# Moving half of the seven-product weight sums in the down projection from the Vector engine to GpSimd

A Trainium2 kernel in raw Bass, reviewed for correctness before it was run.

## The reference

~~~python
import jax, jax.numpy as jnp
from jax import lax
import numpy as np
D_MODEL = 2048
BATCH = 1
SEQ = 256
DEPTH = 2
CHUNK = 64
N_MIXERS = 2
N_LAYERS_A = (DEPTH + 1) // 2
N_LAYERS_B = DEPTH // 2
FOX_HEADS = 16
FOX_HEAD_DIM = D_MODEL // FOX_HEADS
FOX_QKV = FOX_HEADS * FOX_HEAD_DIM
FOX_IN = 3 * FOX_QKV + FOX_HEADS
FOX_Q_BLOCK = 128
FOX_FORGET_BIAS = 3.0
SWA_Q_HEADS = 32
SWA_KV_HEADS = 4
SWA_HEAD_DIM = D_MODEL // SWA_Q_HEADS
SWA_Q = SWA_Q_HEADS * SWA_HEAD_DIM
SWA_KV = SWA_KV_HEADS * SWA_HEAD_DIM
SWA_IN = SWA_Q + 2 * SWA_KV
SWA_WINDOW = 128
SWA_WIN_CHUNKS = SWA_WINDOW // CHUNK
ROPE_THETA = 10000.0
D_FF = 11 * D_MODEL // 4
CONV_WIDTH = 3
EPS = 1e-6
kernel_name = "fox_swa_sink_convglu_hybrid"
def rms_norm(x, g):
    xf = x.astype(jnp.float32)
    y = xf * lax.rsqrt(jnp.mean(xf * xf, axis=-1, keepdims=True) + EPS)
    return (y * g.astype(jnp.float32)).astype(x.dtype)
def rope(x, pos):
    d = x.shape[-1]
    half = d // 2
    inv_freq = ROPE_THETA ** (-jnp.arange(half, dtype=jnp.float32) / half)
    ang = pos.astype(jnp.float32)[:, None] * inv_freq[None, :]
    cos = jnp.cos(ang)[:, None, :]
    sin = jnp.sin(ang)[:, None, :]
    xf = x.astype(jnp.float32)
    x1, x2 = xf[..., :half], xf[..., half:]
    return jnp.concatenate([x1 * cos - x2 * sin, x2 * cos + x1 * sin], axis=-1).astype(x.dtype)
def forgetting_attention(q, k, v, log_f):
    b, s, h, d = q.shape
    nqb = s // FOX_Q_BLOCK
    scale = d ** -0.5
    c = jnp.cumsum(log_f, axis=1)
    c_k = c.transpose(0, 2, 1)[:, :, None, :]
    k_pos = jnp.arange(s)
    q_blocks = q.reshape(b, nqb, FOX_Q_BLOCK, h, d).transpose(1, 0, 2, 3, 4)
    c_blocks = c.reshape(b, nqb, FOX_Q_BLOCK, h).transpose(1, 0, 3, 2)
    q_pos = k_pos.reshape(nqb, FOX_Q_BLOCK)
    def one_block(args):
        qi, ci, pi = args
        logits = jnp.einsum('bqhd,bkhd->bhqk', qi, k).astype(jnp.float32) * scale
        logits = logits + (ci[..., None] - c_k)
        causal = pi[:, None] >= k_pos[None, :]
        logits = jnp.where(causal, logits, -jnp.inf)
        p = jax.nn.softmax(logits, axis=-1).astype(v.dtype)
        return jnp.einsum('bhqk,bkhd->bqhd', p, v)
    out = lax.map(one_block, (q_blocks, c_blocks, q_pos))
    return out.transpose(1, 0, 2, 3, 4).reshape(b, s, h, d)
def shift_chunks(xc, n):
    if n == 0:
        return xc
    nc = xc.shape[1]
    return jnp.pad(xc, ((0, 0), (n, 0), (0, 0), (0, 0), (0, 0)))[:, :nc]
def sliding_window_sink_attention(q, k, v, sinks):
    b, s, hq, d = q.shape
    hkv = k.shape[2]
    g = hq // hkv
    nc = s // CHUNK
    scale = d ** -0.5
    qc = q.reshape(b, nc, CHUNK, hkv, g, d)
    kc = k.reshape(b, nc, CHUNK, hkv, d)
    vc = v.reshape(b, nc, CHUNK, hkv, d)
    kw = jnp.concatenate([shift_chunks(kc, n) for n in range(SWA_WIN_CHUNKS - 1, -1, -1)], axis=2)
    vw = jnp.concatenate([shift_chunks(vc, n) for n in range(SWA_WIN_CHUNKS - 1, -1, -1)], axis=2)
    logits = jnp.einsum('bcqkgd,bcjkd->bckgqj', qc, kw).astype(jnp.float32) * scale
    lag = SWA_WIN_CHUNKS - 1 - jnp.arange(SWA_WIN_CHUNKS * CHUNK) // CHUNK
    valid = jnp.arange(nc)[:, None] >= lag[None, :]
    logits = jnp.where(valid[None, :, None, None, None, :], logits, -jnp.inf)
    sink = sinks.astype(jnp.float32).reshape(hkv, g)[None, None, :, :, None, None]
    m = jnp.maximum(jnp.max(logits, axis=-1, keepdims=True), sink)
    p = jnp.exp(logits - m)
    denom = jnp.sum(p, axis=-1, keepdims=True) + jnp.exp(sink - m)
    p = (p / denom).astype(v.dtype)
    out = jnp.einsum('bckgqj,bcjkd->bcqkgd', p, vw)
    return out.reshape(b, s, hq, d)
def fox_mixer(h, w_in, f_bias, q_g, k_g, w_out):
    b, s, _ = h.shape
    proj = h @ w_in
    q, k, v, f = jnp.split(proj, [FOX_QKV, 2 * FOX_QKV, 3 * FOX_QKV], axis=-1)
    q = rms_norm(q.reshape(b, s, FOX_HEADS, FOX_HEAD_DIM), q_g)
    k = rms_norm(k.reshape(b, s, FOX_HEADS, FOX_HEAD_DIM), k_g)
    v = v.reshape(b, s, FOX_HEADS, FOX_HEAD_DIM)
    log_f = jax.nn.log_sigmoid((f + f_bias).astype(jnp.float32))
    o = forgetting_attention(q, k, v, log_f)
    return o.reshape(b, s, FOX_QKV) @ w_out
def swa_mixer(h, w_in, q_g, k_g, sinks, w_out):
    b, s, _ = h.shape
    pos = jnp.arange(s)
    proj = h @ w_in
    q, k, v = jnp.split(proj, [SWA_Q, SWA_Q + SWA_KV], axis=-1)
    q = rope(rms_norm(q.reshape(b, s, SWA_Q_HEADS, SWA_HEAD_DIM), q_g), pos)
    k = rope(rms_norm(k.reshape(b, s, SWA_KV_HEADS, SWA_HEAD_DIM), k_g), pos)
    v = v.reshape(b, s, SWA_KV_HEADS, SWA_HEAD_DIM)
    o = sliding_window_sink_attention(q, k, v, sinks)
    return o.reshape(b, s, SWA_Q) @ w_out
def causal_depthwise_conv(x, w, bias):
    width = w.shape[0]
    s = x.shape[1]
    xp = jnp.pad(x, ((0, 0), (width - 1, 0), (0, 0)))
    y = bias
    for j in range(width):
        y = y + xp[:, j:j + s] * w[j]
    return y
def conv_glu_ffn(h, w_up, conv_w, conv_b, w_down):
    gu = h @ w_up
    gate, up = jnp.split(gu, 2, axis=-1)
    gate = causal_depthwise_conv(gate, conv_w, conv_b)
    return (jax.nn.silu(gate) * up) @ w_down
def setup_inputs(seed: int = 0) -> dict:
    key = jax.random.key(seed)
    ks = jax.random.split(key, 17)
    def normal(k, shape, scale):
        return jax.random.normal(k, shape, jnp.float32) * scale
    out_scale = (2 * DEPTH) ** -0.5
    return {
        "x": normal(ks[0], (BATCH, SEQ, D_MODEL), 1.0),
        "attn_norm": 1.0 + normal(ks[1], (DEPTH, D_MODEL), 0.1),
        "ffn_norm": 1.0 + normal(ks[2], (DEPTH, D_MODEL), 0.1),
        "fox_w_in": normal(ks[3], (N_LAYERS_A, D_MODEL, FOX_IN), D_MODEL ** -0.5),
        "fox_f_bias": FOX_FORGET_BIAS + normal(ks[4], (N_LAYERS_A, FOX_HEADS), 0.5),
        "fox_q_norm": 1.0 + normal(ks[5], (N_LAYERS_A, FOX_HEAD_DIM), 0.1),
        "fox_k_norm": 1.0 + normal(ks[6], (N_LAYERS_A, FOX_HEAD_DIM), 0.1),
        "fox_w_out": normal(ks[7], (N_LAYERS_A, FOX_QKV, D_MODEL), FOX_QKV ** -0.5 * out_scale),
        "swa_w_in": normal(ks[8], (N_LAYERS_B, D_MODEL, SWA_IN), D_MODEL ** -0.5),
        "swa_q_norm": 1.0 + normal(ks[9], (N_LAYERS_B, SWA_HEAD_DIM), 0.1),
        "swa_k_norm": 1.0 + normal(ks[10], (N_LAYERS_B, SWA_HEAD_DIM), 0.1),
        "swa_sinks": normal(ks[11], (N_LAYERS_B, SWA_Q_HEADS), 0.5),
        "swa_w_out": normal(ks[12], (N_LAYERS_B, SWA_Q, D_MODEL), SWA_Q ** -0.5 * out_scale),
        "ffn_w_up": normal(ks[13], (DEPTH, D_MODEL, 2 * D_FF), D_MODEL ** -0.5),
        "ffn_conv_w": normal(ks[14], (DEPTH, CONV_WIDTH, D_FF), CONV_WIDTH ** -0.5),
        "ffn_conv_b": normal(ks[15], (DEPTH, D_FF), 0.02),
        "ffn_w_down": normal(ks[16], (DEPTH, D_FF, D_MODEL), D_FF ** -0.5 * out_scale),
    }
def reference(x, attn_norm, ffn_norm, fox_w_in, fox_f_bias, fox_q_norm, fox_k_norm,
              fox_w_out, swa_w_in, swa_q_norm, swa_k_norm, swa_sinks, swa_w_out,
              ffn_w_up, ffn_conv_w, ffn_conv_b, ffn_w_down):
    for i in range(DEPTH):
        slot = i // N_MIXERS
        h = rms_norm(x, attn_norm[i])
        if i % N_MIXERS == 0:
            x = x + fox_mixer(h, fox_w_in[slot], fox_f_bias[slot], fox_q_norm[slot],
                              fox_k_norm[slot], fox_w_out[slot])
        else:
            x = x + swa_mixer(h, swa_w_in[slot], swa_q_norm[slot], swa_k_norm[slot],
                              swa_sinks[slot], swa_w_out[slot])
        h = rms_norm(x, ffn_norm[i])
        x = x + conv_glu_ffn(h, ffn_w_up[i], ffn_conv_w[i], ffn_conv_b[i], ffn_w_down[i])
    return x
_drawn_inputs = setup_inputs
def setup_inputs(seed=0):
    import zlib
    import numpy as np
    out = dict(_drawn_inputs(seed))
    spreads = {}
    factors = {'fox_q_norm': 3.259,
     'fox_k_norm': 3.726,
     'swa_q_norm': 7.133,
     'swa_k_norm': 7.045,
     'swa_sinks': 8.0,
     'ffn_conv_b': 6.973}
    for name, (base, spread) in spreads.items():
        noise = np.random.default_rng([zlib.crc32(name.encode()), seed]).standard_normal(out[name].shape)
        drawn = base * np.exp(spread * noise) if base else spread * noise
        out[name] = __import__('jax').numpy.asarray(drawn.astype(out[name].dtype))
    for name, factor in factors.items():
        out[name] = (out[name] * factor).astype(out[name].dtype)
    return out
~~~

## The kernel before

This version passed the check below.

Parts that the change does not touch are left out, as marked.

~~~python
from contextlib import ExitStack
import numpy as np
import concourse.bass as bass
from concourse import mybir
F32 = mybir.dt.float32
F32R = mybir.dt.float32r
ACT = mybir.ActivationFunctionType
ALU = mybir.AluOpType
AX_X = mybir.AxisListType.X
P = 128
D = 2048
T = 256
TT = T // P
KT = D // P
FF = 11 * D // 4
FT = FF // P
LAYERS = 2
EPS = 1e-6
FOX_H, FOX_D = 16, 128
FOX_GROUPS = FOX_H // 4
SWA_H, SWA_KV, SWA_D = 32, 4, 64
SWA_GROUPS = SWA_H // 4
CHUNK = 64
NEG = -1e30
WARM = 11
FILL = 4
RAW = 4
UNIT = 1024
GROUP4 = 8
DOWN_UNITS = FT // 2
UP_GROUPS = FF // 512
OUT_UNITS = KT * D // UNIT
U_FOX = 0
F_AT = 8
U_FOX_OUT = U_FOX + 24 * FOX_GROUPS + 2
U_FFN = [U_FOX_OUT + OUT_UNITS, 0]
U_SWA = U_FFN[0] + 2 * GROUP4 * UP_GROUPS + 4 * DOWN_UNITS
SWA_CHUNKS = 5
U_SWA_OUT = U_SWA + 8 * SWA_CHUNKS
U_FFN[1] = U_SWA_OUT + OUT_UNITS
U_END = U_FFN[1] + 2 * GROUP4 * UP_GROUPS + 4 * DOWN_UNITS
SEVEN = 6
SEVEN_K = [2 * s for s in range(SEVEN)]
PLAIN_K = [k for k in range(DOWN_UNITS) if k not in SEVEN_K]
def down_order():
# ... lines 46 to 55 left out
    plain(0, 8)
    for s in range(SEVEN):
        seven(0, s)
        if s < SEVEN - 1:
            plain(0, 1)
    rest(0, len(left[0]))
    rest(1, 2)
    for s in range(SEVEN):
        seven(1, s)
        plain(1, 1)
# ... lines 66 to 68 left out
DOWN_ORDER = down_order()
FIRST_OF = [min(i for i, s in enumerate(DOWN_ORDER) if s[:2] == ("d", g)) for g in range(4)]
LAST_OF = [max(i for i, s in enumerate(DOWN_ORDER) if s[:2] == ("d", g)) for g in range(4)]
LAST_SEVEN = [max(i for i, s in enumerate(DOWN_ORDER) if s[:2] == ("t", c)) for c in range(2)]
# ... lines 73 to 89 left out
def trunk(nc, x, attn_norm, ffn_norm, fox_w_in, fox_f_bias, fox_q_norm, fox_k_norm, fox_w_out,
# ... lines 91 to 94 left out
    c_rows = nc.dram_tensor("c_rows", (FOX_H, T), F32, kind="Internal").ap()
    with ExitStack() as ctx:
        def sem(name):
            return ctx.enter_context(nc.semaphore(name))
# ... lines 99 to 107 left out
        xk = sb("xk", [P, TT, D])
        raw = [sb(f"raw{s}", [P, UNIT]) for s in range(RAW)]
        whi = [sb(f"whi{s}", [P, UNIT], F32R) for s in range(RAW)]
        wlo = [sb(f"wlo{s}", [P, UNIT], F32R) for s in range(RAW)]
# ... lines 112 to 129 left out
        gbuf = sb("gbuf", [P, 4, T + 2])
        xs = sb("xs", [P, SEVEN, 3, 2, P], F32R, at=hs_at)
        tsum_at = hs_at + SEVEN * 3 * 2 * P * 4
        tsum = sb("tsum", [P, 4, 512], at=tsum_at)
        thi = sb("thi", [P, 4, 512], F32R, at=tsum_at + 8192)
        tlo = sb("tlo", [P, 4, 512], F32R, at=tsum_at + 16384)
        xf = sb("xf", [P, SEVEN, 2, T], at=tsum_at)
        xc = sb("xc", [P, SEVEN, 4, P], at=tsum_at + SEVEN * 2 * T * 4)
        assert tsum_at + 24576 <= place[0]
        place[0] += -place[0] % 512
        region = place[0]
        gs = sb("gs", [P, UP_GROUPS, 4, 2, T], F32R, at=region)
        inr = [region]
        place[0] = region + FT * 2 * T * 4
# ... lines 144 to 202 left out
        ps = ctx.enter_context(nc.psum_tensor("ps", [P, 8, 512], F32))
        w_land = [sem(f"w_land{s}") for s in range(RAW)]
        x_land = [sem(f"x_land{q}") for q in range(4)]
        i_land = sem("i_land")
# ... lines 207 to 259 left out
        v_sink = sem("v_sink")
        s_s = sem("s_s")
        s_mx = sem("s_mx")
        s_nm = sem("s_nm")
        s_sd = sem("s_sd")
        s_ex = sem("s_ex")
        s_l = sem("s_l")
        s_rl = sem("s_rl")
        s_pn = sem("s_pn")
        s_pt = sem("s_pt")
        s_ptc = sem("s_ptc")
        s_pv = sem("s_pv")
        s_oh = sem("s_oh")
        s_ol = sem("s_ol")
        a_v = sem("a_v")
        p_s = sem("p_s")
        v_mx = sem("v_mx")
        v_nm = sem("v_nm")
        v_pn = sem("v_pn")
        a_ex = sem("a_ex")
        v_rl = sem("v_rl")
        p_pt = sem("p_pt")
        a_pt = sem("a_pt")
        p_pv = sem("p_pv")
        a_oh = sem("a_oh")
        v_ol = sem("v_ol")
        a_g = sem("a_g")
        v_gate = sem("v_gate")
        v_gr = sem("v_gr")
        v_yr = sem("v_yr")
        v_tap = sem("v_tap")
        a_silu = sem("a_silu")
        a_u = sem("a_u")
        v_up = sem("v_up")
        v_gu = sem("v_gu")
        a_gh = sem("a_gh")
        v_glo = sem("v_glo")
        p_half = sem("p_half")
        v_out = sem("v_out")
        v_xf = sem("v_xf")
        v_xc = sem("v_xc")
        a_xh = sem("a_xh")
        v_xs = sem("v_xs")
        v_t = sem("v_t")
        a_th = sem("a_th")
        v_tl = sem("v_tl")
        a_ev = sem("a_ev")
        v_e = sem("v_e")
        def rows(w, k0, kk, c0, cc):
            return w[k0 * P:(k0 + kk) * P, c0:c0 + cc].rearrange("(k p) c -> p k c", p=P)
        fox_in, swa_in = fox_w_in[0], swa_w_in[0]
        fox_cols = [0, D, 2 * D]
        F0 = 3 * D + FOX_H - P
        OUT_EARLY = 4
        SWA_OUT_EARLY = 12
        FOX_ORDER = [(g, j) for g in range(4) for j in range(8)]
        SWA_ORDER = [(g, j) for js in ((0, 1, 2, 3, 4), (5,), (6, 7)) for g in (0, 1) for j in js] + FOX_ORDER[16:]
        def fox_unit(i):
            return U_FOX + (i if i < F_AT else i + 2)
        def x_after(n, g):
            return 4 * (n - 1) + g + 1
        def fox_plan():
            steps = []
            for p in range(FOX_GROUPS + 1):
                h, a, m = 4 * p, 4 * (p - 1), 2 * p
                front = {7: [("sq", m), ("rd", m), ("qn", m)], 15: [("sq", m + 1), ("rd", m + 1), ("qn", m + 1)]}
                new = {7: [("ln", m)],
                       9 if p == 0 else 10: [("qt", 2 * m), ("qe", 2 * m)],
                       15: [("ln", m + 1)],
                       16: [("bm", p)],
                       17: [(kind, 2 * m + e) for kind in ("qt", "qe") for e in (2, 3)],
                       18: [("S", h), ("S", h + 1), ("mx", h), ("mx", h + 1)],
                       19: [("ex", h), ("ex", h + 1)],
                       20: [("S", h + 2), ("S", h + 3), ("pn", h), ("pn", h + 1), ("mx", h + 2), ("mx", h + 3)],
                       21: [("ex", h + 2), ("ex", h + 3)],
                       22: [("pn", h + 2), ("pn", h + 3)],
                       23: [("PT", h), ("PT", h + 1), ("evac_f", p)]}
                new[10] = new.get(10, []) + [("qt", 2 * m + 1), ("qe", 2 * m + 1)]
                if p:
                    new[10] = [(kind, 2 * m + e) for kind in ("qt", "qe") for e in (0, 1)]
                old = {1: [("PT", a + 2), ("PT", a + 3), ("PV", a), ("PV", a + 1), ("oh", a), ("oh", a + 1)],
                       3: [("PV", a + 2), ("PV", a + 3), ("oh", a + 2), ("oh", a + 3)]}
                first = {0: [("xt", 0, 1), ("prep", 0, 3), ("ss", 0, 2)], 1: [("xt", 0, 2), ("ss", 0, 3)], 3: [("xt", 0, 3)],
                         4: [("tab", 0)], 5: [("sum", 0)], 6: [("rcol", 0)],
                         7: [("unit", U_FOX + F_AT, "f", 0, 0), ("unit", U_FOX + F_AT + 1, "f", 0, 1)],
                         8: [("gain", 0), ("stats", 0)], 10: [("f1", 0)], 11: [("f2", 0)], 12: [("send", 0)], 14: [("spread", 0)]}
                for i in range(24 if p < FOX_GROUPS else OUT_EARLY):
                    if p < FOX_GROUPS:
                        steps += front.get(i, [])
# ... lines 349 to 403 left out
        def down_plan(layer):
            base, n, steps = U_FFN[layer] + 16 * UP_GROUPS, 2 * layer + 2, []
            for i, (kind, g, k) in enumerate(DOWN_ORDER):
                u = base + i
                steps += {1: [("xf", layer)], 4: [("xc", layer)], 7: [("xs", layer)]}.get(i, [])
# ... lines 409 to 423 left out
            return steps
        def seven_no(layer, c, k):
            return 2 * SEVEN * layer + SEVEN * c + SEVEN_K.index(k)
        def seven_kind(u):
            for layer in range(LAYERS):
                i = u - U_FFN[layer] - 16 * UP_GROUPS
                if 0 <= i < 4 * DOWN_UNITS and DOWN_ORDER[i][0] != "d":
                    return DOWN_ORDER[i][0], seven_no(layer, *DOWN_ORDER[i][1:])
            return None, None
        def head_bank(h):
# ... lines 434 to 462 left out
        GAIN = (0, 2, 1, 3)
        block = ctx.enter_context(nc.Block())
        @block.sync
        def _(sp):
            def load(u, src, slot):
                n = src.shape[1]
                if not isinstance(u, int) or u >= RAW:
                    sp.wait_ge(lo_ready, u - RAW + 1)
                sp.dma_start(raw[slot][:, :].rearrange("p (k c) -> p k c", k=n), src)\
                    .then_inc(w_land[slot], 16)
            def fox_load(p, i):
                u = fox_unit(24 * p + i)
                load(u, rows(fox_in, 2 * (i % 8), 2, fox_cols[i // 8] + 512 * p, 512), u % RAW)
            for q, units in enumerate(((0, 1), (2, 3), (4,), (5,))):
                for t in range(TT):
                    c = slice(512 * q, 512 * q + 512)
# ... lines 479 to 486 left out
            for p in range(FOX_GROUPS):
                for j in range(24):
                    if p == 0 and j < 6:
                        continue
                    if p == 0 and j == F_AT:
                        for i in range(2):
# ... lines 493 to 504 left out
            for n in range(OUT_UNITS):
                load(U_FOX_OUT + n, rows(fox_w_out[0], 2 * (n % 8), 2, 512 * (n // 8), 512), (U_FOX_OUT + n) % RAW)
            def ffn_loads(layer):
                base = U_FFN[layer]
                with sp.Fori(0, UP_GROUPS) as i:
                    for j in range(16):
                        w = ffn_w_up[layer].rearrange("(k p) (h g c) -> p k h g c", p=P, h=2, c=512)
                        k0 = 2 * (j % 8)
                        load(base + 16 * i + j, w[:, k0:k0 + 2, j // 8, i, :], (base + j) % RAW)
                base += 16 * UP_GROUPS
                for i, (kind, g, k) in enumerate(DOWN_ORDER):
                    col = {"d": g, "s": 2 * g, "t": 2 * g + 1}[kind]
                    load(base + i, rows(ffn_w_down[layer], 2 * k, 2, 512 * col, 512), (base + i) % RAW)
            ffn_loads(0)
            sp.wait_ge(unit_done, U_SWA - 8)
            sp.dma_start(swa_tab[:, :, :, :].rearrange("p a t d -> p (a t d)"), consts[:, col["cos"][0]:col["sin"][1]]).then_inc(s_land, 16)
            for n in range(8 * SWA_CHUNKS):
                c0 = 512 * (n // 8 - 1) if n >= 8 else D
                load(U_SWA + n, rows(swa_in, 2 * (n % 8), 2, c0, 512), (U_SWA + n) % RAW)
            for n, (g, j) in enumerate(SWA_ORDER):
                load(U_SWA_OUT + n, rows(swa_w_out[0], 2 * j, 2, 512 * g, 512), (U_SWA_OUT + n) % RAW)
            ffn_loads(1)
            for q in range(4):
                if q < 3:
                    sp.wait_ge(v_x, x_after(4, q))
                for t in range(TT):
                    if q == 3:
                        sp.wait_ge(v_out, t + 1)
                    c = slice(512 * q, 512 * q + 512)
                    sp.dma_start(out[0, t * P:(t + 1) * P, c], xk[:, t, c]).then_inc(o_land, 16)
            sp.wait_ge(o_land, 8 * 16)
        @block.scalar
        def _(act):
            cs = lambda name: consts[:, col[name][0]:col[name][1]]
            act.preload_act_table_set("natural_log_exp_and_others")
            act.dma_start(ident[:, :], cs("ident")).then_inc(i_land, 16)
            act.dma_start(grow[:, 0:2, :], attn_norm.rearrange("l (k p) -> k l p", p=P)).then_inc(g_land, 16)
            def conv_hi(u, slot):
                act.wait_ge(w_land[slot], 16 * (u // RAW + 1))
                if u >= RAW:
                    act.wait_ge(unit_done, u - RAW + 1)
                kind, m = seven_kind(u)
                if kind == "t":
                    act.activation(whi[slot][:, 512:1024], raw[slot][:, 512:1024], ACT.Copy).then_inc(hi_ready, 1)
                    act.wait_ge(v_t, 4 * m + 4)
                    if m:
                        act.wait_ge(v_tl, m)
                    act.activation(thi[:, :, :], tsum[:, :, :], ACT.Copy).then_inc(a_th, 1)
                    return
                act.activation(whi[slot][:, :], raw[slot][:, :], ACT.Copy).then_inc(hi_ready, 1)
            def conv_hi_loop(layer, first, step, i, j):
                u0 = first + j
                act.wait_ge(w_land[u0 % RAW], (step // RAW * 16) * i + 16 * (u0 // RAW + 1))
                act.wait_ge(up_hi, step * i + (step * UP_GROUPS * layer + j + 1))
                act.activation(whi[u0 % RAW][:, :], raw[u0 % RAW][:, :], ACT.Copy).then_inc(hi_ready, 1)
            def square_x(n, g):
                c = slice(512 * g, 512 * g + 512)
                if n:
                    act.wait_ge(v_x, x_after(n, g))
                else:
                    act.wait_ge(x_land[g], TT * 16)
                if 4 * n + g:
                    act.wait_ge(a_ss, 4 * n + g)
                if n == 1:
                    act.wait_ge(f_rd, 2 * FOX_GROUPS)
                for t in range(TT):
                    last = act.activation(sqj[:, t, :], xk[:, t, c], ACT.Square, accum_out=ssp[:, t, g:g + 1])
                last.then_inc(a_ss, 1)
            def prep(n, g, part=range(4)):
                for q in part:
                    k = 4 * g + q
                    if q % 2 == 0:
                        act.wait_ge(p_xt, 8 * n + k // 2 + 1)
                    act.activation(hs[:, k, 0, :], ps[:, xt_banks(n, g) + q // 2, T * (q % 2):T * (q % 2) + T], ACT.Copy,
                                   scale=gains[:, GAIN[n], k:k + 1]).then_inc(a_hh, 1)
            def stats(n):
                b = stats_bank(n)
                act.wait_ge(p_ss, stats_no(n))
                act.activation(rln[:, :], ps[:, b, 0:T], ACT.Ln, bias=eps[:, 0:1], scale=1.0 / D).then_inc(a_rln, 1)
                act.wait_ge(a_rln, stats_no(n))
                act.activation(rbc[:, :], rln[:, :], ACT.Exp, scale=-0.5).then_inc(a_r, 1)
            def step(s):
                kind, n = s[0], s[1]
                if kind == "unit":
                    if n + RAW < U_END:
                        conv_hi(n + RAW, (n + RAW) % RAW)
                elif kind == "ss":
                    square_x(n, s[2])
                elif kind == "prep":
# ... lines 594 to 596 left out
                elif kind == "ev":
                    if s[3] == 0:
                        act.wait_ge(unit_done, s[4] + 1)
                        act.wait_ge(v_tl, SEVEN * (2 * (n // 2 - 1) + s[2] + 1))
                        act.activation(tsum[:, 0, :], ps[:, 6, :], ACT.Copy).then_inc(a_ev, 1)
                elif kind == "xs":
                    act.wait_ge(v_xc, 4 * n + 4)
                    act.activation(xs[:, :, :, 0, :], xc[:, :, 0:3, :], ACT.Copy)
                    act.activation(gs[:, 0:SEVEN, 0, 0, P:T], xc[:, :, 3, :], ACT.Copy).then_inc(a_xh, 1)
                elif kind == "rcol":
                    act.wait_ge(v_ss, n + 1)
# ... lines 608 to 748 left out
            def ffn(layer):
                base, it0 = U_FFN[layer], UP_GROUPS * layer
                def up_group(i, first):
                    for j in range(16):
                        conv_hi_loop(layer, base + RAW, 16, i, j)
                        if first and j == 0:
                            prep(2 * layer + 1, 3)
                        if first and j == 3:
                            stats(2 * layer + 1)
                            act.preload_act_table_set("silu_and_others")
                        if j == 7:
                            act.wait_ge(unit_done, 16 * i + (base + 8))
                            act.wait_ge(v_tap, 3 * i + (3 * it0 + 1))
                            act.activation(gbuf[:, :, 2:T + 2], ps[:, 0:4, 0:T], ACT.Copy).then_inc(a_g, 1)
                        if j == 11:
                            act.wait_ge(v_tap, 3 * i + (3 * it0 + 4))
                            act.activation(ybuf[:, :, :], ybuf[:, :, :], ACT.Silu).then_inc(a_silu, 1)
                        if j == 15:
                            act.wait_ge(unit_done, 16 * i + (base + 16))
                            act.wait_ge(v_glo, i + (it0 + 1))
                            act.activation(hf[:, :, :], ps[:, 4:8, 0:T], ACT.Copy).then_inc(a_u, 1)
                            act.wait_ge(v_gu, i + (it0 + 1))
                            act.activation(gs[:, i, :, 0, :], hf[:, :, :], ACT.Copy).then_inc(a_gh, 1)
                up_group(0, True)
                with act.Fori(1, UP_GROUPS) as i:
                    up_group(i, False)
                act.preload_act_table_set("natural_log_exp_and_others")
                for s in down_plan(layer):
                    step(s)
            act.wait_ge(v_tab, 1)
            prep(0, 0, (0, 1))
            conv_hi(0, 0)
            prep(0, 0, (2, 3))
            conv_hi(1, 1)
            square_x(0, 0)
            prep(0, 1)
            conv_hi(2, 2)
            conv_hi(3, 3)
            square_x(0, 1)
            prep(0, 2)
            for s in fox_plan() + out_plan(U_FOX_OUT, OUT_EARLY, 1):
                step(s)
            ffn(0)
            for s in swa_plan() + out_plan(U_SWA_OUT, SWA_OUT_EARLY, 3):
                step(s)
            ffn(1)
        @block.gpsimd
        def _(pool):
            pool.wait_ge(unit_done, U_SWA)
            pool.memset(prs[:, :, 0:2, CHUNK:P], 0.0).then_inc(g_zero, 1)
        @block.vector
        def _(dve):
            tt = dve.tensor_tensor
            def conv_lo(u):
                slot = u % RAW
                dve.wait_ge(hi_ready, u + 1)
                if U_FOX + F_AT <= u < U_FOX + F_AT + 2:
                    cols = lambda buf, c: buf[slot][:, :].rearrange("p (k c) -> p k c", c=P)[:, :, c:c + FOX_H]
                    tt(cols(whi, FOX_H), cols(raw, P - FOX_H), cols(whi, P - FOX_H).bitcast(F32), ALU.subtract).then_inc(lo_ready, 1)
                    return
                kind, m = seven_kind(u)
                if kind == "s":
                    seven_sums(u, m)
                if kind == "t":
                    half = slice(512, 1024)
                    tt(wlo[slot][:, half], raw[slot][:, half], whi[slot][:, half].bitcast(F32), ALU.subtract).then_inc(lo_ready, 1)
                    dve.wait_ge(a_th, m + 1)
                    tt(tlo[:, :, :], tsum[:, :, :], thi[:, :, :].bitcast(F32), ALU.subtract).then_inc(v_tl, 1)
                    return
                tt(wlo[slot][:, :], raw[slot][:, :], whi[slot][:, :].bitcast(F32), ALU.subtract).then_inc(lo_ready, 1)
            def seven_sums(u, m):
                first, second = raw[u % RAW], raw[(u + 1) % RAW]
                b11, b21 = first[:, 0:512], first[:, 512:1024]
                b12, b22 = second[:, 0:512], second[:, 512:1024]
                dve.wait_ge(w_land[u % RAW], 16 * (u // RAW + 1))
                dve.wait_ge(w_land[(u + 1) % RAW], 16 * ((u + 1) // RAW + 1))
                if m:
                    dve.wait_ge(v_tl, m)
                    dve.wait_ge(v_e, 7 * (m // SEVEN))
                tt(tsum[:, 0, :], b11, b12, ALU.add).then_inc(v_t, 1)
                tt(tsum[:, 1, :], b12, b22, ALU.add).then_inc(v_t, 1)
                dve.wait_ge(v_t, 4 * m + 1)
                tt(tsum[:, 2, :], tsum[:, 0, :], b22, ALU.add).then_inc(v_t, 1)
                dve.wait_ge(v_t, 4 * m + 3)
                tt(tsum[:, 3, :], tsum[:, 2, :], b21, ALU.add).then_inc(v_t, 1)
            def seven_out(n, c, part, u):
                e0, q = 7 * (2 * (n // 2 - 1) + c), lambda b: ps[:, b, :]
                c1, c2 = (slice(512 * g, 512 * g + 512) for g in (2 * c, 2 * c + 1))
                if part == 0:
                    dve.wait_ge(unit_done, u + 1)
                    dve.wait_ge(a_ev, e0 // 7 + 1)
                    tt(tsum[:, 0, :], tsum[:, 0, :], q(4), ALU.subtract).then_inc(v_e, 1)
                    tt(xk[:, 0, c1], xk[:, 0, c1], q(4), ALU.add).then_inc(v_e, 1)
                    dve.wait_ge(v_e, e0 + 1)
                    tt(tsum[:, 1, :], tsum[:, 0, :], q(5), ALU.add).then_inc(v_e, 1)
                    tt(xk[:, 1, c1], xk[:, 1, c1], q(7), ALU.add).then_inc(v_e, 1)
                else:
                    dve.wait_ge(v_e, e0 + 3)
                    tt(xk[:, :, c2], xk[:, :, c2], tsum[:, 1:2, :].to_broadcast([P, TT, 512]), ALU.add).then_inc(v_e, 1)
                    dve.wait_ge(v_e, e0 + 4)
                    tt(xk[:, 1, c1], xk[:, 1, c1], tsum[:, 0, :], ALU.subtract).then_inc(v_e, 1)
                    dve.wait_ge(v_e, e0 + 5)
                    tt(xk[:, 1, c2], xk[:, 1, c2], q(7), ALU.subtract).then_inc(v_e, 1)
            def conv_lo_loop(first, step_, i, j):
                u0 = first + j
                slot = u0 % RAW
                dve.wait_ge(hi_ready, step_ * i + (u0 + 1))
                dve.wait_ge(unit_done, step_ * i + (u0 - RAW + 1))
                tt(wlo[slot][:, :], raw[slot][:, :], whi[slot][:, :].bitcast(F32), ALU.subtract).then_inc(lo_ready, 1)
            def residual(n, g, u):
                b = group_bank(("o", "d", "s", "d")[n - 1], g)
                c = slice(512 * g, 512 * g + 512)
                if n % 2 == 0:
                    dve.wait_ge(v_e, 7 * (2 * (n // 2 - 1) + g // 2 + 1))
                if n == 4 and g == 3:
                    for t in range(TT):
                        dve.wait_ge(p_half if t == 0 else unit_done, 1 if t == 0 else u + 1)
                        tt(xk[:, t, c], xk[:, t, c], ps[:, b + t, :], ALU.add).then_inc(v_out, 1)
                else:
                    dve.wait_ge(unit_done, u + 1)
                    tt(xk[:, :, c], xk[:, :, c], ps[:, b:b + 2, :], ALU.add).then_inc(v_x, 1)
            def prep(n, g, part=range(4)):
                for q in part:
                    k = 4 * g + q
                    if q % 2 == 0:
                        dve.wait_ge(a_hh, KT * n + k + 2)
                    dve.scalar_tensor_tensor(hs[:, k, 1, :], ps[:, xt_banks(n, g) + q // 2, T * (q % 2):T * (q % 2) + T],
                                             gains[:, GAIN[n], k:k + 1], hs[:, k, 0, :].bitcast(F32),
                                             ALU.mult, ALU.subtract).then_inc(v_hl, 1)
            def step(s):
# ... lines 879 to 886 left out
                elif kind == "xf":
                    dve.wait_ge(unit_done, U_FFN[n] + 16 * UP_GROUPS)
                    dve.wait_ge(v_glo, UP_GROUPS * (n + 1) + 1)
                    part = lambda h: gs[:, 0:SEVEN, 0:2, h, :].bitcast(F32)
                    tt(xf[:, :, :, :], part(0), part(1), ALU.add).then_inc(v_xf, 1)
                elif kind == "xc":
                    a11, a21, a12, a22 = (xf[:, :, f, t * P:t * P + P] for f in range(2) for t in range(TT))
# ... lines 894 to 901 left out
                elif kind == "xs":
                    dve.wait_ge(a_xh, n + 1)
                    tt(xs[:, :, :, 1, :], xc[:, :, 0:3, :], xs[:, :, :, 0, :].bitcast(F32), ALU.subtract)
                    tt(gs[:, 0:SEVEN, 0, 1, P:T], xc[:, :, 3, :], gs[:, 0:SEVEN, 0, 0, P:T].bitcast(F32), ALU.subtract).then_inc(v_xs, 1)
                elif kind == "prep":
                    prep(n, s[2])
# ... lines 908 to 914 left out
                elif kind == "f1":
                    r = slice(96, 128)
                    dve.wait_ge(a_fz, 1)
                    tt(fz[r, :], fz[r, :], ps[r, 6, T:2 * T], ALU.add).then_inc(v_f, 1)
                    dve.wait_ge(v_f, 1)
                    tt(fz[r, :], fz[r, :], fe[r, :], ALU.add).then_inc(v_f, 1)
                    dve.wait_ge(v_f, 2)
                    dve.wait_ge(a_r, 1)
                    dve.wait_ge(f_land, 4 * 16)
                    tt(fz[r, :], fz[r, :], rbc[r, :], ALU.mult).then_inc(v_f, 1)
                    dve.wait_ge(v_f, 3)
                    dve.tensor_scalar(fz[r, :], fz[r, :], fb[r, 0:1], None, ALU.add).then_inc(v_f, 1)
                    dve.wait_ge(v_f, 4)
                    dve.memset(fz[96:112, :], 0.0).then_inc(v_f, 1)
# ... lines 929 to 937 left out
                elif kind == "f2":
# ... lines 939 to 942 left out
                    dve.wait_ge(v_f, 9)
                    dve.tensor_tensor_scan(nc_k[r, :], ones_t[r, :], fz[r, :], 0.0, ALU.mult, ALU.add).then_inc(v_c, 1)
                elif kind == "rd":
                    dve.wait_ge(f_sq, n + 1)
# ... lines 947 to 960 left out
                elif kind == "bm":
# ... lines 962 to 966 left out
                    dve.wait_ge(f_land, 4 * 16)
                    tt(bt[:, g4, 0, :], bt[:, g4, 1, :], causal, ALU.add)
                    tt(bt[:, g4, 2, :], bt[:, g4, 2, :], causal, ALU.add).then_inc(v_bm, 1)
                elif kind == "rot":
                    half = SWA_D // 2
# ... lines 972 to 1012 left out
                elif kind == "wr2":
                    h = swa_tile(n)
                    dve.wait_ge(w_t, n + 1)
                    tt(t1[:, :, 0:h, :], t1[:, :, 0:h, :], t2[:, :, 0:h, :], ALU.add).then_inc(w_rope, 1)
                elif kind == "mx":
                    r, b = n % 4, head_bank(n)
                    dve.wait_ge(p_s, n + 1)
                    dve.wait_ge(v_bm, n // 4 + 1)
                    if n >= 2:
                        dve.wait_ge(a_ex, n - 1)
                    for t, cols in enumerate((slice(0, P), slice(P, 3 * P))):
                        last = dve.tensor_tensor_reduce(sc[:, n % 2, cols], ps[:, b, cols],
                                                        bt[:, n, :, :].rearrange("p a c -> p (a c)")[:, cols], 1.0, 3 * NEG,
                                                        ALU.add, ALU.max, mx[:, r, t:t + 1])
                    last.then_inc(v_mx, 1)
                    dve.wait_ge(v_mx, n + 1)
# ... lines 1029 to 1053 left out
                elif kind == "pn2":
                    r = n % 4
                    dve.wait_ge(s_ex, n + 1)
                    tt(lss[:, r, :], lss[:, r, :], ess[:, r, :], ALU.add).then_inc(s_l, 1)
                    dve.wait_ge(s_l, n + 1)
                    dve.reciprocal(rls[:, r, :], lss[:, r, :]).then_inc(s_rl, 1)
# ... lines 1060 to 1064 left out
            def ffn(layer):
                base, it0 = U_FFN[layer], UP_GROUPS * layer
                rms4 = rbc[:, None, :].to_broadcast([P, 4, T])
                def up_group(i, first):
                    for j in range(16):
# ... lines 1070 to 1074 left out
                        if j == 7:
                            dve.wait_ge(a_g, i + (it0 + 1))
                            tt(gbuf[:, :, 2:T + 2], gbuf[:, :, 2:T + 2], ps[:, 0:4, T:2 * T], ALU.add).then_inc(v_gate, 1)
                            dve.wait_ge(v_gate, i + (it0 + 2))
                            dve.wait_ge(a_r, stats_no(2 * layer + 1))
# ... lines 1080 to 1082 left out
                        if 7 <= j < 10:
# ... lines 1084 to 1086 left out
                            for f in range(4):
                                c = lambda m: taps[:, m, i, f:f + 1]
                                if w == 0:
                                    last = dve.tensor_scalar(ybuf[:, f, :], gbuf[:, f, 0:T], c(0), c(3), ALU.mult, ALU.add)
                                else:
                                    last = dve.scalar_tensor_tensor(ybuf[:, f, :], gbuf[:, f, w:w + T], c(w),
                                                                    ybuf[:, f, :], ALU.mult, ALU.add)
                            last.then_inc(v_tap, 1)
                        if j == 13:
                            dve.wait_ge(a_silu, i + (it0 + 1))
                            tt(ybuf[:, :, :], ybuf[:, :, :], rms4, ALU.mult).then_inc(v_yr, 1)
                        if j == 15:
                            dve.wait_ge(a_u, i + (it0 + 1))
                            tt(hf[:, :, :], hf[:, :, :], ps[:, 4:8, T:2 * T], ALU.add).then_inc(v_up, 1)
                            dve.wait_ge(v_up, i + (it0 + 2))
                            dve.wait_ge(v_yr, i + (it0 + 1))
# ... lines 1103 to 1107 left out
                up_group(0, True)
                with dve.Fori(1, UP_GROUPS) as i:
                    up_group(i, False)
                for s in down_plan(layer):
# ... lines 1112 to 1136 left out
        def _(pe):
# ... lines 1138 to 1147 left out
            def seven_unit(s):
                _, u, kind, c, k = s
                layer, i = (0 if u < U_SWA else 1), k // 2
                m, slot = seven_no(layer, c, k), u % RAW
                first, last = k == SEVEN_K[0], k == SEVEN_K[-1]
                w = lambda buf, kj: buf[slot][:, 512 * kj:512 * kj + 512]
                sums = lambda buf, a: buf[:, a, :]
                act_in = lambda f, t: (lambda h: gs[:, i, f, h, t * P:t * P + P])
                mixed = lambda a: (lambda h: xs[:, i, a, h, :])
# ... lines 1157 to 1162 left out
                if kind == "s":
                    if first:
                        pe.wait_ge(v_xs, layer + 1)
                        pe.wait_ge(v_up, UP_GROUPS * (layer + 1) + 1)
                        if c:
                            pe.wait_ge(v_e, 7 * (2 * layer + c))
                    product(4, act_in(0, 0), w(whi, 0), w(wlo, 0), first, last)
                    product(0, act_in(1, 0), w(whi, 1), w(wlo, 1), False, False).then_inc(unit_done, 1)
                    return
                product(2, mixed(2), w(whi, 1), w(wlo, 1), False, False)
                pe.wait_ge(a_th, m + 1)
                pe.wait_ge(v_tl, m + 1)
                product(5, act_in(0, 1), sums(thi, 0), sums(tlo, 0), first, last)
                product(7, mixed(1), sums(thi, 1), sums(tlo, 1), first, last)
                product(6, mixed(0), sums(thi, 2), sums(tlo, 2), first, last)
                product(1, act_in(1, 1), sums(thi, 3), sums(tlo, 3), False, False).then_inc(unit_done, 1)
            def token_unit(s):
                _, u, kind, g, j = s
                if kind in "st":
                    seven_unit(s)
                    return
                at = u - U_FFN[0 if u < U_SWA else 1] - 16 * UP_GROUPS
                opens = at == FIRST_OF[g] if kind == "d" else j == 0
                closes = at == LAST_OF[g] if kind == "d" else j == KT // 2 - 1
# ... lines 1187 to 1190 left out
                for k in (2 * j, 2 * j + 1):
                    if kind == "o" and u < U_FFN[0]:
                        if g == 0:
                            pe.wait_ge(v_ol, k + 1)
# ... lines 1195 to 1201 left out
                    elif kind == "d" and g == 0:
                        pe.wait_ge(v_glo, UP_GROUPS * (0 if u < U_SWA else 1) + k // 4 + 2)
                if u == U_END - 1:
                    pe.wait_ge(lo_ready, u + 1)
# ... lines 1206 to 1225 left out
            def free_group(s):
                _, u, kind, g, j = s
                n = 1 if u < U_FFN[0] else 2 if u < U_SWA else 3 if u < U_FFN[1] else 4
                if kind in "QKV":
                    c = 3 * g + "QKV".index(kind) - 2
# ... lines 1231 to 1249 left out
                if kind == "d":
                    if g == 0:
                        pe.wait_ge(v_gate, UP_GROUPS * (n // 2) + 1)
                elif g == 0:
                    pe.wait_ge(f_qn, 2 * FOX_GROUPS)
# ... lines 1255 to 1259 left out
            def transposes(n, g):
                if n:
                    pe.wait_ge(v_x, x_after(n, g))
                    pe.wait_ge(v_hl, KT * n + 4 * g - (4 if g == 0 else 0))
                    if n == 2 and g == 0:
                        pe.wait_ge(v_up, UP_GROUPS + 1)
                        pe.wait_ge(v_e, 7 * 2)
                else:
                    pe.wait_ge(x_land[g], TT * 16)
# ... lines 1269 to 1398 left out
            def ffn(layer):
                base, it0, n0 = U_FFN[layer], UP_GROUPS * layer, KT * (2 * layer + 1)
                pe.wait_ge(v_x, x_after(2 * layer + 1, 2))
                def up_group(i, first):
                    for j in range(16):
# ... lines 1404 to 1414 left out
                        if j % row:
                            continue
                        order = [(kj, f) for kj in range(2) for f in range(4)]
                        for j2 in range(j, j + row):
# ... lines 1419 to 1433 left out
                up_group(0, True)
                with pe.Fori(1, UP_GROUPS) as i:
                    up_group(i, False)
                for s in down_plan(layer):
# ... lines 1438 to 1455 left out
_INS = ["x", "attn_norm", "ffn_norm", "fox_w_in", "fox_f_bias", "fox_q_norm", "fox_k_norm", "fox_w_out",
        "swa_w_in", "swa_q_norm", "swa_k_norm", "swa_sinks", "swa_w_out", "ffn_w_up", "ffn_conv_w",
        "ffn_conv_b", "ffn_w_down"]
def kernel(**inputs):
# ... lines 1460 to 1463 left out
    for name in _INS:
        a = np.ascontiguousarray(inputs[name])
        arrays[f"in_{name}"] = a
        args.append(nc.dram_tensor(f"in_{name}", a.shape, mybir.dt.from_np(a.dtype), kind="ExternalInput").ap())
    args.append(nc.dram_tensor("out_x", (1, T, D), F32, kind="ExternalOutput").ap())
# ... lines 1469 to 1472 left out
~~~

## The change

The down projection uses a seven-product scheme that needs four sums of weight blocks, `tsum[:, 0..3, :]`, for each pair of weight units. The change gives the two sums that read only raw weights, `b11 + b12` and `b12 + b22`, to the otherwise idle GpSimd engine and leaves the two dependent sums on the Vector engine. A new semaphore `p_t` counts the GpSimd sums, and `v_t` now counts two Vector sums per pair instead of four. The aim is to shorten the Vector engine's work while the weights stream in.

~~~diff
--- before.py
+++ after.py
@@ -300,8 +300,9 @@
         v_xc = sem("v_xc")
         a_xh = sem("a_xh")
         v_xs = sem("v_xs")
         v_t = sem("v_t")
+        p_t = sem("p_t")
         a_th = sem("a_th")
         v_tl = sem("v_tl")
         a_ev = sem("a_ev")
         v_e = sem("v_e")
@@ -545,9 +546,10 @@
                     act.wait_ge(unit_done, u - RAW + 1)
                 kind, m = seven_kind(u)
                 if kind == "t":
                     act.activation(whi[slot][:, 512:1024], raw[slot][:, 512:1024], ACT.Copy).then_inc(hi_ready, 1)
-                    act.wait_ge(v_t, 4 * m + 4)
+                    act.wait_ge(p_t, 2 * m + 2)
+                    act.wait_ge(v_t, 2 * m + 2)
                     if m:
                         act.wait_ge(v_tl, m)
                     act.activation(thi[:, :, :], tsum[:, :, :], ACT.Copy).then_inc(a_th, 1)
                     return
@@ -793,10 +795,28 @@
                 step(s)
             ffn(1)
         @block.gpsimd
         def _(pool):
+            def sums(layer):
+                for i, (kind, c, k) in enumerate(DOWN_ORDER):
+                    if kind != "s":
+                        continue
+                    u = U_FFN[layer] + 16 * UP_GROUPS + i
+                    m = seven_no(layer, c, k)
+                    first, second = raw[u % RAW], raw[(u + 1) % RAW]
+                    b11, b12, b22 = first[:, 0:512], second[:, 0:512], second[:, 512:1024]
+                    pool.wait_ge(w_land[u % RAW], 16 * (u // RAW + 1))
+                    pool.wait_ge(w_land[(u + 1) % RAW], 16 * ((u + 1) // RAW + 1))
+                    pool.wait_ge(v_xs, layer + 1)
+                    if m:
+                        pool.wait_ge(v_tl, m)
+                        pool.wait_ge(v_e, 7 * (m // SEVEN))
+                    pool.tensor_tensor(tsum[:, 0, :], b11, b12, ALU.add).then_inc(p_t, 1)
+                    pool.tensor_tensor(tsum[:, 1, :], b12, b22, ALU.add).then_inc(p_t, 1)
+            sums(0)
             pool.wait_ge(unit_done, U_SWA)
             pool.memset(prs[:, :, 0:2, CHUNK:P], 0.0).then_inc(g_zero, 1)
+            sums(1)
         @block.vector
         def _(dve):
             tt = dve.tensor_tensor
             def conv_lo(u):
@@ -817,20 +837,17 @@
                     return
                 tt(wlo[slot][:, :], raw[slot][:, :], whi[slot][:, :].bitcast(F32), ALU.subtract).then_inc(lo_ready, 1)
             def seven_sums(u, m):
                 first, second = raw[u % RAW], raw[(u + 1) % RAW]
-                b11, b21 = first[:, 0:512], first[:, 512:1024]
-                b12, b22 = second[:, 0:512], second[:, 512:1024]
+                b21, b22 = first[:, 512:1024], second[:, 512:1024]
                 dve.wait_ge(w_land[u % RAW], 16 * (u // RAW + 1))
                 dve.wait_ge(w_land[(u + 1) % RAW], 16 * ((u + 1) // RAW + 1))
                 if m:
                     dve.wait_ge(v_tl, m)
                     dve.wait_ge(v_e, 7 * (m // SEVEN))
-                tt(tsum[:, 0, :], b11, b12, ALU.add).then_inc(v_t, 1)
-                tt(tsum[:, 1, :], b12, b22, ALU.add).then_inc(v_t, 1)
-                dve.wait_ge(v_t, 4 * m + 1)
+                dve.wait_ge(p_t, 2 * m + 2)
                 tt(tsum[:, 2, :], tsum[:, 0, :], b22, ALU.add).then_inc(v_t, 1)
-                dve.wait_ge(v_t, 4 * m + 3)
+                dve.wait_ge(v_t, 2 * m + 1)
                 tt(tsum[:, 3, :], tsum[:, 2, :], b21, ALU.add).then_inc(v_t, 1)
             def seven_out(n, c, part, u):
                 e0, q = 7 * (2 * (n // 2 - 1) + c), lambda b: ps[:, b, :]
                 c1, c2 = (slice(512 * g, 512 * g + 512) for g in (2 * c, 2 * c + 1))
~~~

## The check

The check is the build for the chip, then a run in the instruction-level simulator with its race detector on. The run must end, and the outputs must be finite and agree with the reference within bounds. The ways it can end:

A. it passes
B. a data race: two accesses to the same memory (SBUF, PSUM or DRAM) that nothing orders, a PSUM bank conflict among them
C. a semaphore race: a wait that different increments can meet, or an increment or clear that is not ordered with a wait and can change what the wait sees
D. deadlock or hang: instructions wait on each other for ever, whether the build finds the cycle, the simulator stops, or the run times out
E. NaN or inf turns up in an output or on the way
F. wrong values: finite, but they differ from the reference by more than the check allows
G. a read of memory that was never written or still holds another tile's data, or an access out of bounds
H. the build refuses the kernel: no space, an operand or instruction that the hardware rules do not allow, or a check of the builder such as low-precision accumulation
I. the chip stops the program with an error

## The review, before the run

**Counts.** `m` runs 0..5 and 6..11 in layer 0, then 12..23 in layer 1. The pool loop walks `DOWN_ORDER` and uses the same `u` and `seven_no` as `seven_kind`. Pool increments `p_t` twice per `m`. DVE increments `v_t` twice per `m`.
- DVE waits `p_t >= 2m+2`, so both pool sums are done before it reads `tsum[:, 0, :]`.
- DVE waits `v_t >= 2m+1` between its own two sums.
- ACT waits `p_t >= 2m+2` and `v_t >= 2m+2` before the `thi` copy.
- No shown line keeps the old `4 * m` count.
- Pool starts `m+1` only after `v_tl >= m+1`. That follows DVE's `a_th` wait, hence ACT's copy. No later increment can satisfy an earlier wait.

**`tsum` reuse between pairs.** The last readers of a pair are ACT (`thi`) and DVE (`tlo`). ACT reaches DVE through `a_th`, and DVE releases through `v_tl`. Pool waits `v_tl >= m`. Safe.

**`tsum` as evacuation scratch.** ACT's "ev" step writes `tsum[:, 0, :]` after `v_tl >= SEVEN * (...)`, and `seven_out` updates slots 0 and 1. Pool waits `v_e >= 7 * (m // SEVEN)`, which is 7 at m=6, 14 at m=12 and 21 at m=18. The last `tsum` read is the sixth of each seven increments. Safe.

**Aliasing with `hs`, `xf`, `xc`.** `tsum` occupies the first 8192 bytes at `tsum_at`. `xf` covers 12288 bytes there, and all of it lies over `hs`. DVE's earlier waits, ahead of the sums in its program, used to protect this; pool needs an explicit edge and has `pool.wait_ge(v_xs, layer + 1)`. DVE's "xs" follows `a_xh`, which follows ACT's wait on `v_xc >= 4n+4`, so every `xf` read is over. "xf" itself waits for all up units, so PE has finished with `hs`. Later `hs` writes for n=2 follow PE's `v_e >= 14`, which lies downstream of every layer-0 pool sum.

**Deadlock on `v_xs`: least trusted.** If DVE reached `seven_sums` for m=0 before its own "xs", it would wait on `p_t` while pool waited on `v_xs`. The body of `plain` is left out. If `plain(0, 8)` meant eight units, the first "t" would be index 9 and ACT would convert it at step 5.
- `thi` covers bytes 8192..16384 and `xc` starts at 12288.
- That conversion would destroy `xc` before ACT's "xs" at step 7.
- The earlier version passed, so this order is excluded.

Sixteen units, eight k for two groups, fits the total of 88. The first "s" is then index 16. With a look-ahead of at most `RAW` = 4, DVE reaches it at step 12 or later, after step 7.

**`raw` slots.** Pool waits for both `w_land` values before reading. SP reloads a slot only after `lo_ready >= u - RAW + 1`. `conv_lo(u)` increments `lo_ready` after `seven_sums`, which waited on `p_t`. Pool's reads of both slots are therefore ordered before either reload, and `w_land` cannot run past the awaited value.

**Other progress.** `sums(0)` needs only units before `U_SWA`, so it cannot delay the `prs` memset in a cycle. `sums(1)` follows the memset. Pool has no other program.

**Legality and numerics.** Operands are fp32 `[P, 512]` in SBUF, with no PSUM. The Trainium skill's "GPSIMD Engine Reference" describes a `TENSOR_TENSOR` add there, run in fp32 on the elementwise path. It warns that consecutive Pool instructions are no barrier between cores; the two adds here are independent. The skill's "SBUF — State Buffer" page makes contention with DVE a lock, which costs time and not correctness. The sums are the same single fp32 additions.

**Residual risk.** A left-out line could use `v_t` with old counts, or already define `p_t`.

A 90%, B 3%, C 1%, D 3%, E 0.5%, F 1%, G 0.5%, H 1%, I 0%.

Forecast: A

## The result

The version passed the check. It also gave the right result on a Trainium2 chip.

## Which parts matter

Each of these was run through the same check:

- the change without its part at lines 549 to 549 (from `act.wait_ge(v_t, 4 * m + 4)`) of the kernel before: deadlocked ("DeadlockException: Deadlock detected! / simulate(): machine quiescent with 9 timeline(s) still parked — deadlock: /   core 0 I-2247: parked on SemWait { wait: SyncWait { sync_type: semaphore, id: 205, ant_name: Some("v_t"), wait_mode: sem_ge_imm, wait_value: Some(4), wait_reg: None }, receive_overhead_ns: 8 }")
- the change without its part at lines 797 to 799 (from `pool.wait_ge(unit_done, U_SWA)`) of the kernel before: deadlocked ("DeadlockException: Deadlock detected! / simulate(): machine quiescent with 13 timeline(s) still parked — deadlock: /   core 0 I-13946: parked on DeviceAcquire { device: Engine { engine: Pool, component: WAIT_STAGE }, role: OTHER, parts: DeviceParts { mask: 65535, mode: 0 } }")

## Why

The change splits one chain of four sums over two engines. As far as the printed code shows, it holds because the edges traced below come from waits with matching counts.

**Counts.** For each pair `m`, Pool adds 2 to `p_t` and the Vector engine adds 2 to `v_t`. The old code added 4 to `v_t`. All three printed `v_t` waits of the old code are gone or rewritten:
- ACT waits `act.wait_ge(v_t, 2 * m + 2)`.
- The Vector engine waits `dve.wait_ge(v_t, 2 * m + 1)` between its two sums.
- The former first sum is covered by `dve.wait_ge(p_t, 2 * m + 2)`.

The first run with a part left out shows how tight this is. With ACT's old wait at `m` = 0, the wait value is 4.
- On the Vector engine, `seven_sums` for `m` = 0 brings `v_t` to 2. Later in its program, `conv_lo` of the "t" unit stops at `dve.wait_ge(a_th, m + 1)`. The next `v_t` increments, those of `m` = 1, lie behind that wait.
- On ACT, the `thi` copy that sends `a_th` lies behind the `v_t` wait.

Each waits for the other. The tool names `v_t` with `wait_value: Some(4)`, as this predicts.

**Pool is the only source of `p_t`.** In the second run the Pool part is left out, so nothing increments `p_t`.
- The Vector engine stops in `seven_sums` for `m` = 0, before the subtraction that sends `lo_ready` for that "s" unit.
- The unit therefore never completes and `unit_done` stays short of `U_SWA`.
- Pool's first instruction is then `pool.wait_ge(unit_done, U_SWA)`.

The printed line shows a timeline parked on Pool's wait stage, which agrees. It shows one of 13 parked timelines and does not name `p_t`; that link is by reading.

The same dependency explains why `sums(0)` stands before that wait. Placed after it, Pool would wait for units that need its own sums (not run).

**Reuse of `tsum`.** After the first pair, Pool overwrites slots 0 and 1 only after `pool.wait_ge(v_tl, m)`. The Vector engine sends `v_tl` with the `tlo` subtraction, which follows `a_th` and therefore ACT's read. At the change of column pair, `pool.wait_ge(v_e, 7 * (m // SEVEN))` asks for 7, 14 and 21 at `m` = 6, 12 and 18. `seven_out` sends seven increments per column pair, and the last read of `tsum` is in the sixth. This wait puts Pool after those reads of the evacuation scratch; no run removes it, and whether the `lo_ready` gate on the weight loads already gives the same order is not settled.

**Reuse of `raw`.** SP reloads a slot after `sp.wait_ge(lo_ready, u - RAW + 1)`. The Vector engine increments `lo_ready` for the "s" unit after `seven_sums`, which has waited for both Pool sums. Both slots of the pair are therefore read before either is reloaded.

**Overlap with `xf`.** `tsum` and `xf` start at the same address. `pool.wait_ge(v_xs, layer + 1)` puts Pool after the "xs" step, when all reads of `xf` are over. No run removes this wait. SP's `lo_ready` gate may already give the same order, because the second weight unit of the first pair cannot be loaded until the Vector engine has converted earlier units. Whether the wait is necessary is not settled.

**Not settled.** `down_order` and the Vector engine's unit step are partly left out, so the place of the first "s" unit is inferred. No run shows whether the kernel became faster.

## On a chip

The result reports a right answer on a Trainium2 chip too, so correctness is not left open for that run. Time is: by the Trainium skill's "SBUF — State Buffer", a Vector instruction with two SBUF inputs and a GpSimd instruction that reads SBUF can block each other, and no timing is shown.

## The review in hindsight

The forecast was right. The deciding step was the count of increments per pair with the remark "No shown line keeps the old `4 * m` count"; the run with the old ACT wait restored deadlocks on that value, 4.

The review also traced `raw` reuse through `lo_ready` and `p_t`, and `tsum` reuse through `v_tl` and `v_e`, from printed lines.

One statement goes further than its support: "pool needs an explicit edge" for the overlap with `xf`. By the review's own placement, the first "s" unit has index 16. SP loads index 17 only after the conversion of index 13, which with a look-ahead of at most 4 comes at step 9 or later, after "xs" at step 7. That chain would already order Pool after the `xf` reads. The `v_xs` wait is sound, but its necessity was not shown.

## What to carry to other kernels

When part of a chain moves to another engine, recompute every wait on the old semaphore: one wait left at four increments per trip, when only two now arrive, deadlocked this kernel. Give the moved work its own semaphore, and check that the new engine's instructions stand before any wait on that engine that depends on their result. For each buffer that the moved work reads or writes, find the wait that keeps the old order on the new engine, including buffers that share its address.
